# A change to a kernel

A Trainium2 kernel in raw Bass. Each change is traced through the code before it is run; then its result is given, and at the end why.

## The inputs

From the reference program:

~~~python
D_MODEL = 1024
BATCH = 1
SEQ = 512
DEPTH = 2
DEC_BATCH = 8
DEC_SEQ = 1
PAST_LEN = 1024
PAGE_SIZE = 128
N_MIXERS = 2
N_SWA_LAYERS = (DEPTH + 1) // 2
N_SSM_LAYERS = DEPTH // 2
HEAD_DIM = 64
N_HEADS = D_MODEL // HEAD_DIM
N_KV_HEADS = 4
GQA_GROUP = N_HEADS // N_KV_HEADS
WINDOW = 128
ATTN_BLOCK = WINDOW
CACHE_WIN = min(WINDOW, PAST_LEN)
PROMPT_WIN = min(WINDOW, SEQ)
SSM_GROUP = 16
N_SSM_GROUPS = D_MODEL // SSM_GROUP
SSM_STATE = 64
D_FF = 2816
CONV_W = 3
RMS_EPS = 1e-6
DT_MIN = 1e-3
DT_MAX = 1e-1
kernel_name = "swa_sink_s5_convffn_hybrid_step"
F32 = jnp.float32
~~~

The reference program's inputs, by name, type and shape:

~~~text
x_prompt: float32 [1, 512, 1024]
x_sample: float32 [8, 1, 1024]
cache_k: float32 [1, 8, 128, 4, 64]
cache_v: float32 [1, 8, 128, 4, 64]
state_ssm_re: float32 [1, 8, 64, 64]
state_ssm_im: float32 [1, 8, 64, 64]
state_conv: float32 [2, 8, 2, 5632]
norm_mix: float32 [2, 1024]
norm_ffn: float32 [2, 1024]
w_qkv: float32 [1, 1024, 1536]
w_o: float32 [1, 1024, 1024]
q_norm: float32 [1, 64]
k_norm: float32 [1, 64]
sinks: float32 [1, 16]
ssm_a_re: float32 [1, 64, 64]
ssm_a_im: float32 [1, 64, 64]
ssm_log_dt: float32 [1, 64]
ssm_b_re: float32 [1, 64, 64, 16]
ssm_b_im: float32 [1, 64, 64, 16]
ssm_c_re: float32 [1, 64, 16, 64]
ssm_c_im: float32 [1, 64, 16, 64]
ssm_d: float32 [1, 1024]
w_glu: float32 [1, 1024, 2048]
w_up: float32 [2, 1024, 5632]
conv_w: float32 [2, 3, 5632]
conv_b: float32 [2, 5632]
w_down: float32 [2, 2816, 1024]
~~~

## The kernel

This version passes the check below. Parts that the changes do not touch are left out, as marked.

~~~python
import math
from contextlib import ExitStack
import concourse.bass as bass
from concourse import mybir
ALU = mybir.AluOpType
ACT = mybir.ActivationFunctionType
AX = mybir.AxisListType
F32 = mybir.dt.float32
F32R = mybir.dt.float32r
BF16 = mybir.dt.bfloat16
P = 128
D, SEQ, NS = 1024, 512, 8
TOK = SEQ + NS
HALF = TOK // 2
KT = D // P
# ... lines 16 to 20 left out
GROUPS, GC, ST = 64, 16, 64
CH = 8
NC = SEQ // CH
GP = GROUPS // 2
JQ = 4
NJ = GP // JQ
# ... lines 27 to 30 left out
PI = math.pi
STAGES = [("qkv", "wqkv", 0, 12, KT), ("wo", "wo", 0, 8, KT)]
for _l in range(2):
    if _l:
        STAGES.append(("glu", "wglu", 0, 16, KT))
    for _h in range(2):
        STAGES.append((f"up{_l}{_h}", "wup", (_l * 2 + _h) * 2 * NPAIR, 2 * NPAIR, KT))
        STAGES.append((f"dn{_l}{_h}", "wdn", (_l * 2 + _h) * KT, KT, NPAIR))
# ... lines 39 to 54 left out
def trunk_program(nc, i, o):
    with ExitStack() as ctx:
        sems = {}
        def sem(name):
            if name not in sems:
                sems[name] = ctx.enter_context(nc.semaphore(name))
            return sems[name]
        cur = [(nc.sbuf_base + 63) // 64 * 64]
        def place(name, cols, dt=F32, at=None):
            size = (cols * (2 if dt == BF16 else 4) + 31) // 32 * 32
            off = cur[0] if at is None else at
            if at is None:
                cur[0] += size
            t = nc.alloc_sbuf_tensor_at(name, [P, cols], dt, offset=off)
            return t, off
        x, _ = place("x", KT * TOK)
        w_raw, w_hi, w_lo, w_end = [], [], [], []
        for b in range(2):
            for group, name, dt in ((w_raw, "w_raw", F32), (w_hi, "w_hi", F32R), (w_lo, "w_lo", F32R)):
                t, off = place(f"{name}{b}", NPAIR * P, dt)
                group.append(t)
                w_end.append(off + 4 * KT * P)
        hx_hi, HX = place("hx_hi", KT * TOK, F32R)
        hx_lo, _ = place("hx_lo", KT * TOK, F32R)
        hid_hi, D0 = place("hid_hi", NPAIR * TOK, F32R)
        hid_lo, _ = place("hid_lo", NPAIR * TOK, F32R)
        op_hi, _ = place("op_hi", KT * TOK, F32R, at=D0)
        op_lo, _ = place("op_lo", KT * TOK, F32R, at=D0 + 4 * KT * TOK)
        D1 = cur[0]
        XW = NC + NS + 1
        UW = NC + 2 * NS
        YW = NC + NS
        cur[0] += 4 * (GROUPS * UW + 2 * GP * XW)
        qkvT, _ = place("qkvT", 12 * TOK, at=D1)
        vtok, _ = place("vtok", NB * 256, at=D1 + 48 * TOK)
        vc, _ = place("vc", NS * 256, at=D1 + 48 * TOK + 4096)
        kc, _ = place("kc", NS * 256, at=D0 + 8 * KT * TOK)
        new_rows, _ = place("new_rows", 512, at=D0 + 8 * KT * TOK + 8192)
        probs = [place(f"probs{b}", NB * 256, at=HX + 4096 * b)[0] for b in range(6)]
        probsT = [place(f"probsT{b}", 7 * P, at=HX + 24576 + 3584 * b)[0] for b in range(2)]
        mask, _ = place("mask", 256, at=HX + 31744)
        ksT, _ = place("ksT", NS * 2 * P, at=D0 + 25088)
        s_st, _ = place("s_st", P, at=D0 + 20864)
        s_pr, _ = place("s_pr", P, at=D0 + 21376)
        s_pT, _ = place("s_pT", P, at=D0 + 21888)
        q_new, _ = place("q_new", 8 * NS, at=HX + 32768)
        qn_sq, _ = place("qn_sq", 8 * NS, at=D0 + 22400)
        kp = [place("kp0", TOK, at=D0 + 8 * KT * TOK + 10240)[0]]
        k_rms = [place(f"k_rms{b}", TOK, at=D0 + 16384 + 2080 * b)[0] for b in range(2)]
        qn_rms, _ = place("qn_rms", 8 * NS, at=D0 + 20544)
        up_row = [place(f"up_row{b}", UCOL, at=D1 + 2112 * b)[0] for b in range(2)]
        conv = [place(f"conv{b}", TOK, at=D1 + 4224 + 2112 * b)[0] for b in range(2)]
        silu_g, _ = place("silu_g", TOK, at=D1 + 8448)
        hid, _ = place("hid", TOK, at=D1 + 10560)
        toep, _ = place("toep", CH * GROUPS * GC, at=D0)
        recs = [place(f"recs{b}", JQ * 2 * P, at=D0 + 32768 + 4096 * b)[0] for b in range(2)]
        ROTS = 5
        rots = [[place(f"rot{b}_{r}", JQ * NC, at=D0 + 40960 + 2048 * b + 1024 * r if b < 2 else w_end[2 * b - 4 + r])[0]
                 for r in range(2)] for b in range(ROTS)]
        wst, _ = place("wst", GP * 2 * P, at=HX)
        yc = [place(f"yc{b}", CH * P, at=HX + 4 * CH * P * b)[0] for b in range(2)]
        u_in, _ = place("u_in", GROUPS * UW, at=D1)
        xst, _ = place("xst", GP * 2 * XW, at=D1 + 4 * GROUPS * UW)
        hg, _ = place("hg", KT * TOK, at=D1 + 4 * GROUPS * UW)
        z_hi, _ = place("z_hi", KT * TOK, F32R, at=D1)
        z_lo, _ = place("z_lo", KT * TOK, F32R, at=D1 + 4 * GROUPS * UW)
        glu_in = [place(f"glu_in{b}", TOK, at=D0 + 2112 * b)[0] for b in range(2)]
        glu_out, _ = place("glu_out", TOK, at=D0 + 4224)
        ones, _ = place("ones", P)
        head_mean, _ = place("head_mean", P)
        q_rms, _ = place("q_rms", 8 * 2 * NB)
        nq_rms, _ = place("nq_rms", 8 * 2 * NB)
        kq_gain, _ = place("kq_gain", 1)
        ident, _ = place("ident", P)
        ident16, _ = place("ident16", P, BF16)
        masks, _ = place("masks", 1024, BF16)
        gains, _ = place("gains", 4 * KT)
        qk_gain, _ = place("qk_gain", 2)
        dskip, _ = place("dskip", GROUPS)
        step_sel, _ = place("step_sel", CH)
        rstd_u, _ = place("rstd_u", UW)
        sink, _ = place("sink", HEADS)
        nsink, _ = place("nsink", HEADS)
        sink_row, _ = place("sink_row", 1)
        nsink_row, _ = place("nsink_row", 1)
        eps, _ = place("eps", 1)
        soft, _ = place("soft", 6 * 12)
        s_soft, _ = place("s_soft", 8)
        sq = [place(f"sq{b}", TOK)[0] for b in range(2)]
        sqs, SQS = place("sqs", TOK)
        kp.append(place("kp1", TOK, at=SQS)[0])
        rstd, _ = place("rstd", TOK)
        cw, _ = place("cw", 44 * 3)
        cb, _ = place("cb", 44)
        cbuf, _ = place("cbuf", 2 * 44 * NS)
        pre, _ = place("pre", 44 * NS)
        crow, _ = place("crow", 44 * 10)
        h0, _ = place("h0", 2 * GP * NS)
        ah0, _ = place("ah0", 2 * GP * NS)
        x_fin, _ = place("x_fin", 2 * GP)
        mag8, _ = place("mag8", GP)
        rec, REC = place("rec", JQ * 2 * P)
        ptmp, _ = place("ptmp", 2 * JQ * 64)
# ... lines 158 to 165 stand in the diff
        vtmp = [place(f"vtmp{b}", JQ * NC, at=REC + 2048 + 1024 * b)[0] for b in range(2)]
        sel_w = ptmp[:, 0:240]
        rstd2 = sq[0][:, 0:UW]
        resp_t = rstd[:, 0:512]
        decay = [sq[0][:, 0:JQ * NC], rstd[:, 0:JQ * NC]]
        zst = [place(f"zst{b}", 2 * JQ * NC, at=CC + 2048 * b)[0] for b in range(2)]
        prm, _ = place("prm", 16 * GP, at=D0 + 8192)
        braw, _ = place("braw", 2 * GP * GC, at=D0)
        btmp, _ = place("btmp", 2 * GP * GC, at=D0 + 4096)
        assert cur[0] <= nc.sbuf_usable_end, (cur[0], nc.sbuf_usable_end)
        ps = ctx.enter_context(nc.psum_tensor("ps", [P, 8, 512], F32))
        def scratch(name, shape):
            return nc.dram_tensor(name, shape, F32).ap()
        g_scr = scratch("g_scr", (NJ, P, JQ * 2 * P))
        c_scr = scratch("c_scr", (NJ, P, JQ * 2 * P))
        e_scr = scratch("e_scr", (NJ, P, 2 * JQ * NC))
# ... lines 182 to 196 left out
        sq_done, sqs_done = sem("sq_done"), sem("sqs_done")
# ... lines 198 to 201 left out
        ones_in, attn_in, late_in = sem("ones_in"), sem("attn_in"), sem("late_in")
# ... lines 203 to 207 left out
        def loop(eng, n, first, body):
            for k in range(first):
                body(k)
            with eng.Fori(first, n) as k:
# ... lines 212 to 218 stand in the diff
            return eng.dma_start(dst[:, CH * k:CH * (k + 1), NS:NS + NC],
                                 h3[:, CH * k:CH * (k + 1), s * NC:(s + 1) * NC])
        SPG = 5
# ... lines 222 to 227 left out
        def lowest(blk):
            return P if blk == 0 else 0
        def by_step(ap):
            return ap.rearrange("p (c s) -> p s c", s=CH)
# ... lines 232 to 234 left out
        def _(sp):
            def load_tile(stage, n, b):
# ... lines 237 to 243 left out
                src = i[w][bass.ds(at, 1)].rearrange("o p c -> (o p) c")
                sp.dma_start(w_raw[b][:, 0:kt * P], src).then_inc(w_in[b], 16)
# ... lines 246 to 251 left out
            def store(dst, src):
                sp.dma_start(dst, src).then_inc(out_done, 16)
# ... lines 254 to 282 left out
            sp.sem_inc(sem("attn_stored"), 1)
# ... lines 284 to 292 left out
            def conv_out(layer):
                sp.wait_ge(crow_done, 44 * (layer + 1))
                store(o["conv_rows"][layer], crow[:])
                store(o["conv_second"][layer], cbuf[:, 44 * NS:2 * 44 * NS])
            u3 = u_in[:].rearrange("p (g c) -> p g c", g=GROUPS)
            def u_tile(k):
                sp.wait_ge(sem(f"h_out{k % 2}"), 16 * (k // 2 + 1))
                for s in range(SPG):
                    gather(sp, k, s).then_inc(sem("u_in"), 16)
# ... lines 302 to 308 stand in the diff
            for k in range(KT):
                sp.wait_ge(sem("h_done"), k + 1)
                sp.dma_start(h_scr[k * P:(k + 1) * P, :], tiles(hg, k)).then_inc(sem(f"h_out{k % 2}"), 16)
# ... lines 312 to 315 left out
            def load_rots(j):
                if j >= ROTS:
                    sp.wait_ge(sem("x_done"), j - ROTS + 1)
                for r in range(2):
                    sp.dma_start(rots[j % ROTS][r][:], e_scr[j][:, r * JQ * NC:(r + 1) * JQ * NC]
                                 ).then_inc(sem(f"e_in{j % ROTS}"), 16)
            def load_recs(j):
                if j >= 2:
                    sp.wait_ge(sem("y_mm"), j - 1)
                sp.dma_start(recs[j % 2][:], c_scr[j]).then_inc(sem(f"c_in{j % 2}"), 16)
# ... lines 326 to 334 stand in the diff
            for h in range(2):
                sp.wait_ge(sem("rsb_full"), h + 1)
                sp.wait_ge(sem("toep_zeroed"), h + 1)
                for t in range(CH):
                    n, c = GC * (t + 1), CH * h + t
# ... lines 340 to 346 left out
            for j in range(2, NJ):
                load_recs(j)
                if j + 3 < NJ:
                    load_rots(j + 3)
            conv_out(0)
            sp.wait_ge(sem("x_fin_done"), NJ)
            sp.wait_ge(sem("v_used"), NJ)
# ... lines 354 to 368 left out
        def _(pool):
            pl = sem("pool_step")
            done = [0]
            def after(ins):
                done[0] += 1
                ins.then_inc(pl, 1)
                pool.wait_ge(pl, done[0])
            pool.dma_start(ones[:], i["ones"]).then_inc(ones_in, 16)
            for n, name in enumerate(("a_re", "a_im")):
                pool.dma_start(prm[:, n * GP:(n + 1) * GP], i[name]).then_inc(prm_in, 16)
            for e in range(2):
                pool.dma_start(prm[64 * e:64 * e + 64, 2 * GP:3 * GP],
                               i["log_dt"][e:e + 1, :].to_broadcast([64, GP])).then_inc(prm_in, 16)
            for n, name in enumerate(("b_re", "b_im")):
                pool.dma_start(braw[:, n * GP * GC:(n + 1) * GP * GC], i[name]).then_inc(prm_in, 16)
            for n, name in enumerate(("c_re", "c_im")):
                pool.dma_start(cc[:, n * GP * GC:(n + 1) * GP * GC], i[name]).then_inc(prm_in, 16)
            for n, name in enumerate(("h0_re", "h0_im")):
                pool.dma_start(h0[:, n * GP * NS:(n + 1) * GP * NS], i[name]).then_inc(prm_in, 16)
            for t, name in ((ident, "ident"), (qk_gain, "qk_gain"),
                            (ident16, "ident16"), (masks, "masks")):
                pool.dma_start(t[:], i[name]).then_inc(attn_in, 16)
            pool.dma_start(sink[:], i["sinks"].to_broadcast([P, HEADS])).then_inc(attn_in, 16)
# ... lines 392 to 395 left out
            for t, name in ((dskip, "dskip"), (step_sel, "step_sel")):
                pool.dma_start(t[:], i[name]).then_inc(late_in, 16)
            def pre_rows():
# ... lines 399 to 401 left out
                for r, out in ((0, c3[:, 0]), (1, p3)):
                    after(pool.tensor_tensor(out, c3[:, r], w3[:, :, r:r + 1].to_broadcast([P, 44, NS]),
                                             ALU.mult))
                after(pool.tensor_tensor(p3, p3, c3[:, 0], ALU.add))
                pool.sem_inc(sem("pre_done"), 1)
# ... lines 407 to 415 stand in the diff
                after(tt(o_re, t0, t1, ALU.add if conj else ALU.subtract))
# ... lines 417 to 487 stand in the diff
            pool.wait_ge(crow_done, 44)
            u3 = u_in[:].rearrange("p (g c) -> p g c", g=GROUPS)
            pool.memset(u3[:, :, 0:NS], 0.0)
            pool.memset(u3[:, :, NS + NC:UW], 0.0).then_inc(sem("u_zeroed"), 1)
            def u_tile(k):
                pool.wait_ge(sem(f"h_out{k % 2}"), 16 * (k // 2 + 1))
                for s in range(SPG, CH):
                    gather(pool, k, s).then_inc(sem("u_in_late"), 16)
                g = slice(CH * k, CH * (k + 1))
                pool.dma_start(u3[0:GC, g, 0:NS], h3[:, g, SEQ:TOK]).then_inc(sem("u_in_late"), 16)
                pool.dma_start(u3[P - GC:P, g, NS + NC:UW], h3[:, g, SEQ:TOK]).then_inc(sem("u_in_late"), 16)
            for k in range(KT - 1):
                u_tile(k)
            pool.wait_ge(units_done, BASE["glu"] + 2)
            for h in range(2):
# ... lines 503 to 517 stand in the diff
            pool.memset(x4[:, :, :, NS:NS + 1], 0.0)
            h4 = h0[:].rearrange("p (r q n) -> p r q n", r=2, q=GP)
            for ri in range(2):
                ins = pool.tensor_copy(x4[:, :, ri, 0:NS], h4[:, ri])
            ins.then_inc(sem("x_seeded"), 1)
            f3 = x_fin[:].rearrange("p (q r) -> p q r", r=2)
            for j in range(NJ):
                z = zst[j % 2][:].rearrange("p (r q c) -> p r q c", r=2, q=JQ)
                e = [t[:].rearrange("p (q c) -> p q c", q=JQ) for t in rots[j % ROTS]]
                t0 = ptmp[:, 0:JQ * 64].rearrange("p (q c) -> p q c", q=JQ)
                t1 = ptmp[:, JQ * 64:JQ * 128].rearrange("p (q c) -> p q c", q=JQ)
                out = x4[:, JQ * j:JQ * (j + 1), :, NS + 1:NS + 1 + NC]
                pool.wait_ge(sem("z_done"), j + 1)
                tt = pool.tensor_tensor
                tt(t0, z[:, 0], e[0], ALU.mult)
                after(tt(t1, z[:, 1], e[1], ALU.mult))
                after(tt(out[:, :, 0, :], t0, t1, ALU.subtract))
                tt(t0, z[:, 1], e[0], ALU.mult)
                after(tt(t1, z[:, 0], e[1], ALU.mult))
                tt(out[:, :, 1, :], t0, t1, ALU.add).then_inc(sem("x_done"), 1)
# ... lines 538 to 543 left out
        def _(act):
# ... lines 545 to 548 left out
            def norm_in(n, k, b, slots=2):
                if not (n == 0 and isinstance(k, int) and k < 2):
                    act.wait_ge(sqs_done, n * KT + k + 1 - slots)
                if n != 2:
                    act.activation(sq[b][:], tiles(x, k), ACT.Square).then_inc(sq_done, 1)
                if n in HX_NORM:
                    act.activation(tiles(hx_hi, k), tiles(x, k), ACT.Copy,
                                   scale=gains[:, bass.ds(n * KT + k, 1)]).then_inc(hx_hi_done, 1)
                if n == 2:
                    g = gains[:, bass.ds(n * KT + k, 1)]
                    act.activation(hg[:, bass.ds(k * TOK, SEQ)].rearrange("p (s c) -> p s c", s=CH),
                                   by_step(x[:, bass.ds(k * TOK, SEQ)]), ACT.Copy, scale=g)
                    act.activation(hg[:, bass.ds(k * TOK + SEQ, NS)], x[:, bass.ds(k * TOK + SEQ, NS)],
                                   ACT.Copy, scale=g).then_inc(sem("h_done"), 1)
                    act.activation(sq[b][:], tiles(x, k), ACT.Square).then_inc(sq_done, 1)
# ... lines 564 to 618 left out
            def prepare(it, b, u):
# ... lines 620 to 623 left out
                elif u == 1:
# ... lines 625 to 630 left out
                elif u == 3:
# ... lines 632 to 635 left out
                elif u >= 4:
# ... lines 637 to 641 left out
                    elif u in (6, 7):
                        keys_turned(u - 6)
                    elif u == 9:
# ... lines 645 to 654 left out
            def attn_exp(a):
                act.wait_ge(sem("maxed"), a + 1)
                low, s, r = soft_of(a)
                for blk in range(NB):
                    v = probs[a % 6][:, blk * 256 + lowest(blk):blk * 256 + 256]
                    act.activation(v, v, ACT.Exp, bias=low[:, blk:blk + 1], scale=-1.0,
                                   accum_out=s[:, blk:blk + 1])
# ... lines 662 to 714 left out
            def ffn(layer, half):
# ... lines 716 to 737 left out
                if layer == 0 and half == 0:
                    act.wait_ge(sem("attn_stored"), 1)
# ... lines 740 to 753 left out
            def responses_out(h):
                act.wait_ge(sem("resp_done"), 4 * h + 4)
# ... lines 756 to 758 left out
            def decays(j):
# ... lines 760 to 764 left out
                act.activation(decay[b].rearrange("p (q c) -> p q c", q=JQ)[:, :, 1:NC],
                               mag8[:, JQ * j:JQ * (j + 1)].rearrange("p (q o) -> p q o", o=1).to_broadcast(
                                   [P, JQ, NC - 1]), ACT.Copy).then_inc(sem("decay_made"), 1)
# ... lines 768 to 808 left out
        def _(dve):
            dv = sem("dve_step")
            done = [0]
            def after(ins):
                done[0] += 1
                ins.then_inc(dv, 1)
                dve.wait_ge(dv, done[0])
# ... lines 816 to 877 left out
            a_re, a_im, dt = pk[0], pk[1], pk[2]
# ... lines 879 to 884 left out
            def cmul(out, a_r, a_i, src, n):
                s4 = src[:].rearrange("p (r q c) -> p r q c", r=2, q=GP)
                o4 = out[:].rearrange("p (r q c) -> p r q c", r=2, q=GP)
                t4 = btmp[:, 0:2 * GP * n].rearrange("p (r q c) -> p r q c", r=2, q=GP)
                tt(t4[:, 0], s4[:, 0], a_r, ALU.mult)
                after(tt(t4[:, 1], s4[:, 1], a_i, ALU.mult))
                after(tt(o4[:, 0], t4[:, 0], t4[:, 1], ALU.subtract))
                tt(t4[:, 0], s4[:, 1], a_r, ALU.mult)
                after(tt(t4[:, 1], s4[:, 0], a_i, ALU.mult))
                after(tt(o4[:, 1], t4[:, 0], t4[:, 1], ALU.add))
            def angles():
                dve.wait_ge(prm_in, 160)
                dve.wait_ge(sem("prm_act"), 1)
                tt(pk[3], a_re, dt, ALU.mult).then_inc(sem("prm_dve"), 1)
# ... lines 899 to 1001 left out
            def masked(j, half):
                dve.wait_ge(sem(f"scored{half}"), j + 1)
                for e in range(2):
                    a = 2 * j + e
                    for blk in (2 * half, 2 * half + 1):
                        lo, c0 = lowest(blk), (blk % 2) * 256
                        n = 8 * j + 2 * blk + e
                        h = a_head(a)
                        ins = dve.tensor_tensor_reduce(
                            probs[a % 6][:, blk * 256 + lo:blk * 256 + 256],
                            ps[:, 2 * e + half, c0 + lo:c0 + 256], mask[:, lo:256],
                            nq_rms[:, n:n + 1], nsink[:, h:h + 1], ALU.add, ALU.min,
                            soft_of(a)[0][:, blk:blk + 1])
                    if half:
                        ins.then_inc(sem("maxed"), 1)
                    elif e == 1:
                        ins.then_inc(sem("first_taken"), 1)
            def weights(a):
# ... lines 1020 to 1023 left out
                for blk in range(NB):
                    v = probs[a % 6][:, blk * 256 + lowest(blk):blk * 256 + 256]
                    ins = ts(v, v, r[:, blk:blk + 1], None, ALU.mult)
# ... lines 1027 to 1080 left out
            def residual(name, n=None):
# ... lines 1082 to 1085 left out
                def work(it, b, u):
                    if n is not None:
# ... lines 1088 to 1090 left out
            def ffn(layer, half):
                hb = (2 * layer + half) * NPAIR
                if half == 0:
                    dve.wait_ge(sem("pre_done"), layer + 1)
                    if layer == 0:
                        dve.wait_ge(sem("attn_stored"), 1)
# ... lines 1097 to 1111 left out
                def work(it, b, u):
                    t = 2 * it + b + 22 * half
# ... lines 1114 to 1126 left out
                    else:
                        dve.wait_ge(silu_done, hb + it + 1)
                        dve.wait_ge(conv_done, n + 1)
                        if not (hb == 0 and isinstance(it, int) and it == 0):
                            dve.wait_ge(hid_ready, hb + it)
# ... lines 1132 to 1142 stand in the diff
                tt(v, v, rstd_u[:].rearrange("p (o c) -> p o c", o=1).to_broadcast([P, CH, UW]),
                   ALU.mult).then_inc(sem("u_ready"), 1)
            def weights_out(j):
                dve.wait_ge(sem("g_turned"), j + 1)
                dve.tensor_copy(wst[:, j * 1024 + 512:(j + 1) * 1024],
                                ps[:, turn_bank(j) + 1, :]).then_inc(sem("wst_dve"), 1)
            def responses_out(h):
                dve.wait_ge(sem("resp_turned"), h + 1)
# ... lines 1151 to 1165 stand in the diff
                    dve.wait_ge(sd_done, 3)
                    dve.reciprocal(rstd_u[:], rstd2).then_inc(rstd_done, 1)
                    dve.wait_ge(rstd_done, 3)
# ... lines 1169 to 1179 stand in the diff
                dve.wait_ge(sem("x_fin_done"), j + 1)
                c0 = j * TOK
                in_steps = "p (c b s) -> p b s c"
                tt(z_lo[:, c0:c0 + SEQ].rearrange(in_steps, b=2, s=CH // 2), turned,
                   z_hi[:, c0:c0 + SEQ].bitcast(F32).rearrange(in_steps, b=2, s=CH // 2), ALU.subtract)
                tt(z_lo[:, c0 + SEQ:c0 + TOK], ps[:, 6, 0:NS],
                   z_hi[:, c0 + SEQ:c0 + TOK].bitcast(F32), ALU.subtract).then_inc(op_ready, 1)
            a4 = ah0[:].rearrange("p (r q n) -> p r q n", r=2, q=GP)
            for j in range(NJ):
                b = j % 2
                v = [ps[:, 2 * b + ri, 0:288].rearrange("p (q c) -> p q c", q=JQ) for ri in range(2)]
# ... lines 1191 to 1195 left out
                tt(vt[0], v[0][:, :, 0:NC], e[0], ALU.mult)
                after(tt(vt[1], v[1][:, :, 0:NC], e[1], ALU.mult))
                after(tt(vr[0], vt[0], vt[1], ALU.add))
                tt(vt[0], v[1][:, :, 0:NC], e[0], ALU.mult)
                after(tt(vt[1], v[0][:, :, 0:NC], e[1], ALU.mult))
                after(tt(vr[1], vt[0], vt[1], ALU.subtract))
                for ri in range(2):
# ... lines 1203 to 1213 stand in the diff
                ins.then_inc(sem("z_done"), 1)
# ... lines 1215 to 1227 stand in the diff
                dve.wait_ge(units_done, u + 3)
                if b == 0:
                    dve.tensor_copy(halves(glu_in[0][:]), acc(0)).then_inc(evac, 1)
# ... lines 1231 to 1242 left out
        def _(pe):
# ... lines 1244 to 1260 left out
            def step_stat():
                pe.wait_ge(sqs_done, KT * 3)
                pe.wait_ge(sem("sel_made"), 1)
                for c0 in (0, NS + NC):
                    pe.matmul(ps[:, 0, c0:c0 + NS], ones[:], sqs[:, SEQ:TOK], start=True, stop=True)
                for t in range(CH):
                    at = (CH - 1 - t) * GC
                    ins = pe.matmul(ps[:, 0, NS:NS + NC], sel_w[:, at:at + P], by_step(sqs[:, 0:SEQ])[:, t],
                                    start=(t == 0), stop=(t == CH - 1))
# ... lines 1270 to 1297 left out
            def query_stat(t):
# ... lines 1299 to 1304 left out
                for blk in range(NB):
                    c0 = (t % 4) * 8 + 2 * blk
                    ins = pe.matmul(ps[:, bank, c0:c0 + 2], s[:, blk * P:(blk + 1) * P],
                              head_mean[:].rearrange("p (e c) -> p e c", e=2)[:, :, 0], start=True, stop=True)
                ins.then_inc(sem("qk_stat"), 1)
            def qt(t, c0, n, e=None):
                rows = slice(0, P) if e is None else slice(64 * e, 64 * e + 64)
                return qkvT[rows, t * TOK + c0:t * TOK + c0 + n]
            def values_turn():
# ... lines 1314 to 1316 left out
                for blk in range(NB):
                    for v in range(2):
                        c0 = (blk % 2) * 256 + v * P
                        ins = pe.transpose(ps[:, 6 + blk // 2, c0:c0 + P], qt(10 + v, blk * P, P), ident[:])
                ins.then_inc(sem("v_turned"), 1)
            def rows_turn():
                pe.wait_ge(sem("qk_normed"), 2)
                for v in range(4):
                    ins = pe.transpose(ps[0:NS, 6, v * P:(v + 1) * P], qt((10, 11, 8, 9)[v], SEQ, NS), ident[:])
                ins.then_inc(sem("rows_turned"), 1)
            def keys_turn(r):
# ... lines 1328 to 1332 left out
                for m in range(8):
                    c0 = (8 * r + m) * P
                    ins = pe.transpose(ps[:, 4 + m // 4, (m % 4) * P:(m % 4) * P + P], kc[:, c0:c0 + P], ident[:])
                ins.then_inc(sem("ks_turned"), 1)
            for u in range(12):
# ... lines 1338 to 1341 left out
                elif u in (2, 3):
                    key_stat(u - 2)
                elif u == 4:
                    values_turn()
                elif u >= 5:
# ... lines 1347 to 1351 left out
            def scores(j, half):
# ... lines 1353 to 1360 left out
                for blk in (2 * half, 2 * half + 1):
# ... lines 1362 to 1364 left out
                    for e in range(2):
                        r = slice(64 * e, 64 * e + 64)
                        ins = pe.matmul(ps[:, 2 * e + half, c1 - w:c1],
                                        qkvT[r, (4 * p + g) * TOK + blk * P:(4 * p + g) * TOK + (blk + 1) * P],
                                        kp[p][r, k0 * P:k0 * P + w], start=True, stop=True)
                ins.then_inc(sem(f"scored{half}"), 1)
# ... lines 1371 to 1382 left out
            for n in range(NS):
                for p in range(2):
                    for e in range(2):
                        r = slice(64 * e, 64 * e + 64)
# ... lines 1387 to 1390 left out
            def sample_turn(r):
                if r == 0:
                    pe.wait_ge(sem("s_st_done"), 1)
                    pe.transpose(ps[:, 7, P:2 * P], s_st[:], ident[:]).then_inc(sem("s_turned"), 1)
                else:
                    pe.wait_ge(sem("s_pr_done"), 1)
                    pe.transpose(ps[:, 7, 2 * P:3 * P], s_pr[:], ident[:]).then_inc(sem("s_pturned"), 1)
# ... lines 1398 to 1411 left out
            def turn(a):
# ... lines 1413 to 1415 left out
                elif a >= 2:
                    pe.wait_ge(sem("pT_odd"), a // 2)
                for blk in range(NB):
                    for prev in ((0,) if blk == 0 else (1, 0)):
                        slot = 2 * blk - prev
                        c0 = blk * 256 + (0 if prev else P)
                        ins = pe.transpose(ps[:, 4 + slot // 4, (slot % 4) * P:(slot % 4) * P + P],
                                           probs[a % 6][:, c0:c0 + P], ident[:])
                ins.then_inc(sem("p_turned"), 1)
            def pv(j):
# ... lines 1426 to 1430 left out
                for blk in range(NB):
                    for prev in ((0,) if blk == 0 else (1, 0)):
                        slot = 2 * blk - prev
                        for e in range(2):
                            v0 = (blk - prev) * 256 + (2 * p + e) * HD
                            ins = pe.matmul(ps[64 * e:64 * e + 64, out_bank(j), blk * P:(blk + 1) * P],
                                            vtok[:, v0:v0 + HD], probsT[e][:, slot * P:(slot + 1) * P],
                                            start=(prev == 1 or blk == 0), stop=(prev == 0))
# ... lines 1439 to 1463 left out
            def turn_tables(j):
# ... lines 1465 to 1470 left out
                for q in range(JQ):
                    for ri in range(2):
                        m = 2 * q + ri
                        ins = pe.transpose(ps[:, turn_bank(j) + m // 4, (m % 4) * P:(m % 4) * P + P],
                                           g4[:, q, ri, :], ident[:])
                ins.then_inc(sem("g_turned"), 1)
            def responses(j):
                g4 = tables(j)
                if j == 0:
                    pe.wait_ge(sem("g_in"), 16 * NJ)
                pe.wait_ge(sem("ccd_done"), j + 1)
                if j == 4:
                    pe.wait_ge(sem("resp_out"), 1)
                for ri in range(2):
                    for q in range(JQ):
                        ins = pe.matmul(ps[32 * q:32 * q + 32, 6, (j % 4) * P:(j % 4) * P + P],
                                        ccd_view(j)[:, q, ri].rearrange("p e c -> p (e c)"), g4[:, q, ri, :],
                                        start=(ri == 0), stop=(ri == 1), skip_group_check=True)
                ins.then_inc(sem("resp_done"), 1)
            def turn_responses(h):
                pe.wait_ge(sem("resp_out"), h + 1)
                if h == 1:
                    pe.wait_ge(sem("rsb_full"), 1)
                for m in range(4):
# ... lines 1495 to 1504 stand in the diff
                    pe.wait_ge(sem("v_used"), j - 1)
                for q in range(JQ):
                    gp = JQ * j + q
                    for ri in range(2):
                        for e in range(2):
                            g = 2 * gp + e
                            c0 = (gp * 2 + ri) * P + 64 * e
                            ins = pe.matmul(ps[64 * e:64 * e + 64, 2 * (j % 2) + ri, q * 72:(q + 1) * 72],
                                            wst[:, c0:c0 + 64], u_in[:, g * UW + NS:(g + 1) * UW],
                                            start=True, stop=True)
                ins.then_inc(sem("v_done"), 1)
            def outputs(j):
                if j == 0:
                    pe.wait_ge(sem("toep_in0"), 16 * CH)
                if j == NJ // 2:
                    pe.wait_ge(sem("toep_in1"), 16 * CH)
# ... lines 1521 to 1523 left out
                t3 = toep[:].rearrange("p (h t g c) -> p h t g c", h=2, t=CH, c=GC)
                def y_out(q, e):
                    return ps[0:YW, 4 + e, q * P:(q + 1) * P]
                for q in range(JQ):
                    for e in range(2):
                        g = 2 * (JQ * j + q) + e
                        pe.matmul(y_out(q, e), u_in[:, g * UW:g * UW + YW], t3[:, g // 32, :, g % 32, :],
# ... lines 1531 to 1535 left out
                for q in range(JQ):
                    for ri in range(2):
                        c0 = ((JQ * j + q) * 2 + ri) * XW
                        for e in range(2):
                            r = slice(64 * e, 64 * e + 64)
                            ins = pe.matmul(y_out(q, e), xst[r, c0:c0 + YW], c5[r, q, ri, :], start=False,
                                            stop=(ri == 1), skip_group_check=True)
                ins.then_inc(sem("y_mm"), 1)
            def turn_outputs(j):
# ... lines 1545 to 1547 left out
                for t in range(CH):
                    ins = pe.transpose(ps[:, 6 + t // 4, (t % 4) * YW:(t % 4 + 1) * YW],
                                       yc[j % 2][0:YW, t * P:(t + 1) * P], ident[0:YW, 0:YW])
                ins.then_inc(sem("z_turned"), 1)
            for j in range(NJ):
# ... lines 1553 to 1562 left out
            for j in range(NJ + 3):
                if 2 <= j < NJ:
# ... lines 1565 to 1567 left out
                if 2 <= j < NJ + 2:
# ... lines 1569 to 1574 left out
def kernel(**inputs):
# ... lines 1576 to 1596 left out
    d["ident"] = np.eye(P, dtype=f)
# ... lines 1598 to 1606 left out
    d["dskip"] = np.tile(a["ssm_d"][0].reshape(GROUPS, GC).T, (CH, 1))
    d["step_sel"] = np.kron(np.eye(CH), np.ones((GC, 1))).astype(f)
# ... lines 1609 to 1612 left out
    d["a_re"] = a["ssm_a_re"][0].reshape(GP, P).T
    d["a_im"] = a["ssm_a_im"][0].reshape(GP, P).T
    d["log_dt"] = a["ssm_log_dt"][0].reshape(GP, 2).T
    for n in ("re", "im"):
        d["b_" + n] = a["ssm_b_" + n][0].reshape(GP, P, GC).transpose(1, 0, 2).reshape(P, GP * GC)
        d["c_" + n] = a["ssm_c_" + n][0].reshape(GP, 2, GC, ST).transpose(1, 3, 0, 2).reshape(P, GP * GC)
# ... lines 1619 to 1626 left out
    arrays, ins, res = {}, {}, {}
# ... lines 1628 to 1630 left out
        ins[name] = nc.dram_tensor(f"in_{name}", v.shape, _mybir.dt.from_np(v.dtype), kind="ExternalInput").ap()
    for name, shape in outs.items():
        res[name] = nc.dram_tensor(f"out_{name}", shape, _mybir.dt.from_np(f), kind="ExternalOutput").ap()
# ... lines 1634 to 1647 left out
~~~

## The check

Each version is built for the chip and then run in the instruction-level simulator with its race detector on. The run must end, and the outputs must be finite and agree with the reference within bounds. A version can fail by a data race, a semaphore race, a deadlock, NaN or inf, wrong values, a read of memory that it has not written, or a refusal by the build. The simulator fills memory that was never written with NaN and refuses most reads of bytes that still belong to an earlier tile.

## Change 1, to the kernel above

~~~diff
--- before.py
+++ after.py
@@ -158,8 +158,10 @@
         bb, BB = place("bb", 2 * GP * GC)
         cc, CC = place("cc", 2 * GP * GC)
         NL = 9
-        pw, _ = place("pw", NL * 2 * 2 * GP)
-        ccd, _ = place("ccd", 4 * JQ * 2 * 2 * GC, at=BB)
+        pw, PW = place("pw", NL * 2 * 2 * GP)
+        ccd = [place(f"ccd{h}", 4 * JQ * 2 * 2 * GC, at=(BB, PW)[h])[0] for h in range(2)]
+        recd = [rec, place("rec1", JQ * 2 * P, at=D1 + 12672 + 16384)[0]]
+        e_all, _ = place("e_all", 2 * GP * NC, at=D1 + 12672)
         rsb = [sq[1], sqs]
         skip_d = [place(f"skip_d{h}", GROUPS * GC // 2, at=(REC, CC + 2048)[h])[0] for h in range(2)]
         vrot = [place(f"vrot{b}", JQ * NC, at=REC + 1024 * b)[0] for b in range(2)]
@@ -212,7 +214,7 @@
                 body(k)
         def ccd_view(j):
             n = JQ * 2 * 2 * GC
-            return ccd[:, (j % 4) * n:(j % 4 + 1) * n].rearrange("p (q r e c) -> p q r e c", q=JQ, r=2, e=2)
+            return ccd[j // 4][:, (j % 4) * n:(j % 4 + 1) * n].rearrange("p (q r e c) -> p q r e c", q=JQ, r=2, e=2)
         h3 = h_scr.rearrange("(g c) t -> c g t", c=GC)
         def gather(eng, k, s):
             dst = u_in[GC * s:GC * (s + 1), :].rearrange("p (g c) -> p g c", g=GROUPS)
@@ -302,7 +304,8 @@
             load_unit("dn01", 0)
             load_unit("dn01", 1)
             sp.wait_ge(units_done, BASE["dn01"] + 2)
-            sp.wait_ge(sem("g_out"), 16 * NJ)
+            for b in range(2):
+                sp.wait_ge(sem(f"g_out{b}"), 16 * NJ // 2)
             for j in range(NJ):
                 sp.dma_start(wst[:, j * 1024:(j + 1) * 1024], g_scr[j]).then_inc(sem("g_in"), 16)
             sp.wait_ge(sem("u_zeroed"), 1)
@@ -326,9 +329,9 @@
             u_tile(KT - 1)
             sp.wait_ge(units_done, BASE["glu"] + 2)
             load_unit("glu", 1)
-            sp.wait_ge(sem("c_out"), 16 * NJ)
             for b in range(2):
-                sp.wait_ge(sem(f"e_out{b}"), 16 * NJ // 2)
+                sp.wait_ge(sem(f"c_out{b}"), 16 * NJ // 2)
+            sp.wait_ge(sem("e_out"), 32)
             load_rots(0)
             load_rots(1)
             load_recs(0)
@@ -407,9 +410,12 @@
             pool.wait_ge(conv_in, 48)
             pre_rows()
             pool.wait_ge(sem("bb_done"), 1)
-            def cmul(o_re, o_im, a_re, a_im, b_re, b_im, n, conj=False):
-                t0 = ptmp[:, 0:JQ * n].rearrange("p (q n) -> p q n", q=JQ)
-                t1 = ptmp[:, JQ * 64:JQ * (64 + n)].rearrange("p (q n) -> p q n", q=JQ)
+            def cmul(o_re, o_im, a_re, a_im, b_re, b_im, conj=False, temps=None):
+                if temps is None:
+                    n = a_re.shape[2]
+                    temps = [ptmp[:, h * JQ * 64:h * JQ * 64 + JQ * n].rearrange("p (q n) -> p q n", q=JQ)
+                             for h in range(2)]
+                t0, t1 = temps
                 tt = pool.tensor_tensor
                 tt(t0, a_re, b_re, ALU.mult)
                 after(tt(t1, a_im, b_im, ALU.mult))
@@ -417,71 +423,77 @@
                 tt(t0, a_im, b_re, ALU.mult)
                 after(tt(t1, a_re, b_im, ALU.mult))
                 after(tt(o_im, t0, t1, ALU.subtract if conj else ALU.add))
-            def power(level, kind, j, n):
+            def power(level, kind, n, j=None):
                 res = []
                 for ri in range(2):
-                    at = ((level * 2 + ri) * 2 + kind) * GP + j * JQ
-                    res.append(pw[:, at:at + JQ].rearrange("p (q o) -> p q o", o=1).to_broadcast([P, JQ, n]))
+                    at, m = ((level * 2 + ri) * 2 + kind) * GP, GP
+                    if j is not None:
+                        at, m = at + j * JQ, JQ
+                    res.append(pw[:, at:at + m].rearrange("p (q o) -> p q o", o=1).to_broadcast([P, m, n]))
                 return res
-            r5 = rec[:].rearrange("p (q r s c) -> p q r s c", q=JQ, r=2, s=CH)
-            r4 = rec[:].rearrange("p (q r n) -> p q r n", q=JQ, r=2)
-            def seed(src, s, j):
+            def seed(dst, src, s, j):
                 for ri in range(2):
                     at = ri * GP * GC + j * JQ * GC
-                    ins = pool.tensor_copy(r5[:, :, ri, s, :],
+                    ins = pool.tensor_copy(dst[:].rearrange("p (q r s c) -> p q r s c", q=JQ, r=2, s=CH)[:, :, ri, s, :],
                                            src[:, at:at + JQ * GC].rearrange("p (q c) -> p q c", q=JQ))
                 after(ins)
-            def blk(ri, s, n):
-                return r4[:, :, ri, s * GC:(s + n) * GC]
+            def grow(t, lev, dst, src, n, j, conj=False):
+                r4 = t[:].rearrange("p (q r n) -> p q r n", q=JQ, r=2)
+                o, a = slice(dst * GC, (dst + n) * GC), slice(src * GC, (src + n) * GC)
+                pr, pi = power(lev, 0, n * GC, j)
+                cmul(r4[:, :, 0, o], r4[:, :, 1, o], r4[:, :, 0, a], r4[:, :, 1, a], pr, pi, conj)
             pool.wait_ge(op_ready, 9)
+            pool.wait_ge(sem("attn_stored"), 1)
             for j in range(NJ):
-                if j >= 1:
-                    pool.wait_ge(sem("g_out"), 16 * j)
-                seed(bb, CH - 1, j)
+                if j >= 2:
+                    pool.wait_ge(sem(f"g_out{j % 2}"), 16 * (j // 2))
+                t = recd[j % 2]
+                seed(t, bb, CH - 1, j)
                 for lev, dst, src, n in ((0, 6, 7, 1), (1, 4, 6, 2), (2, 0, 4, 4)):
-                    pr, pi = power(lev, 0, j, n * GC)
-                    cmul(blk(0, dst, n), blk(1, dst, n), blk(0, src, n), blk(1, src, n), pr, pi, n * GC)
-                pool.dma_start(g_scr[j], rec[:]).then_inc(sem("g_out"), 16)
+                    grow(t, lev, dst, src, n, j)
+                pool.dma_start(g_scr[j], t[:]).then_inc(sem(f"g_out{j % 2}"), 16)
             for j in range(NJ):
-                pool.wait_ge(sem("g_out"), 16 * NJ) if j == 0 else pool.wait_ge(sem("c_out"), 16 * j)
-                seed(cc, 0, j)
-                pr, pi = power(0, 0, j, GC)
-                cmul(blk(0, 1, 1), blk(1, 1, 1), blk(0, 0, 1), blk(1, 0, 1), pr, pi, GC, True)
+                if j >= 2:
+                    pool.wait_ge(sem(f"c_out{j % 2}"), 16 * (j // 2))
+                else:
+                    pool.wait_ge(sem(f"g_out{j}"), 16 * NJ // 2)
+                t = recd[j % 2]
+                seed(t, cc, 0, j)
+                grow(t, 0, 1, 0, 1, j, True)
+                r5 = t[:].rearrange("p (q r s c) -> p q r s c", q=JQ, r=2, s=CH)
                 for ri in range(2):
                     ins = pool.tensor_copy(r5[:, :, ri, 0, :], r5[:, :, ri, 1, :])
                 after(ins)
                 for lev, dst, src, n in ((0, 1, 0, 1), (1, 2, 0, 2), (2, 4, 0, 4)):
-                    pr, pi = power(lev, 0, j, n * GC)
-                    cmul(blk(0, dst, n), blk(1, dst, n), blk(0, src, n), blk(1, src, n), pr, pi,
-                         n * GC, True)
-                pool.dma_start(c_scr[j], rec[:]).then_inc(sem("c_out"), 16)
-            pool.wait_ge(sem("c_out"), 16 * NJ)
-            for j in range(NJ):
-                if j >= 2:
-                    pool.wait_ge(sem(f"e_out{j % 2}"), 16 * (j // 2))
-                e_t = rec[:, j % 2 * 2 * JQ * NC:(j % 2 + 1) * 2 * JQ * NC]
-                e4 = e_t.rearrange("p (r q c) -> p r q c", r=2, q=JQ)
-                for ri, v in enumerate(power(3, 1, j, 1)):
-                    ins = pool.tensor_copy(e4[:, ri, :, 0:1], v)
-                after(ins)
-                for lev in range(6):
-                    n = 1 << lev
-                    pr, pi = power(3 + lev, 1, j, n)
-                    cmul(e4[:, 0, :, n:2 * n], e4[:, 1, :, n:2 * n], e4[:, 0, :, 0:n],
-                         e4[:, 1, :, 0:n], pr, pi, n)
-                pool.dma_start(e_scr[j], e_t).then_inc(sem(f"e_out{j % 2}"), 16)
+                    grow(t, lev, dst, src, n, j, True)
+                pool.dma_start(c_scr[j], t[:]).then_inc(sem(f"c_out{j % 2}"), 16)
+            e4 = e_all[:].rearrange("p (r q c) -> p r q c", r=2, q=GP)
+            for ri, v in enumerate(power(3, 1, 1)):
+                ins = pool.tensor_copy(e4[:, ri, :, 0:1], v)
+            after(ins)
+            for b in range(2):
+                pool.wait_ge(sem(f"c_out{b}"), 16 * NJ // 2)
+            for lev in range(6):
+                n = 1 << lev
+                pr, pi = power(3 + lev, 1, n)
+                cmul(e4[:, 0, :, n:2 * n], e4[:, 1, :, n:2 * n], e4[:, 0, :, 0:n], e4[:, 1, :, 0:n], pr, pi,
+                     temps=[t[:, 0:GP * n].rearrange("p (q n) -> p q n", q=GP) for t in recd])
+            for ri in range(2):
+                pool.dma_start(e_scr.rearrange("j p (r n) -> r p j n", r=2)[ri],
+                               e_all[:, ri * GP * NC:(ri + 1) * GP * NC].rearrange("p (j n) -> p j n", j=NJ)
+                               ).then_inc(sem("e_out"), 16)
             def block_diagonals(j):
                 d = ccd_view(j)
-                if j >= 4:
-                    pool.wait_ge(sem("resp_done"), j - 3)
                 c4 = cc[:].rearrange("p (r q c) -> p q r c", r=2, q=GP)
                 for e in range(2):
                     r = slice(64 * e, 64 * e + 64)
                     after(pool.tensor_copy(d[r, :, :, e, :], c4[r, JQ * j:JQ * (j + 1)]))
                 pool.sem_inc(sem("ccd_done"), 1)
-            after(pool.memset(ccd[:], 0.0))
-            for j in range(4):
+            for h in range(2):
+                after(pool.memset(ccd[h][:], 0.0))
+            for j in range(NJ):
                 block_diagonals(j)
+            pool.wait_ge(sem("e_out"), 32)
             after(pool.memset(sel_w, 0.0))
             pool.memset(sel_w[:, 112:112 + GC], 1.0 / D).then_inc(sem("sel_made"), 1)
             pool.wait_ge(hid_ready, 2 * NPAIR)
@@ -503,15 +515,13 @@
                 pool.memset(toep[:, h * CH * 512:(h + 1) * CH * 512], 0.0).then_inc(sem("toep_zeroed"), 1)
                 if h == 0:
                     u_tile(KT - 1)
-                    for j in range(4, NJ):
-                        block_diagonals(j)
             x4 = xst[:].rearrange("p (q r c) -> p q r c", q=GP, r=2)
             for b in range(2):
                 pool.wait_ge(sem(f"h_out{b}"), 8 * KT)
             pool.wait_ge(sem("rstd_u_done"), 1)
             pool.wait_ge(sem("u_in"), 16 * SPG * KT)
             pool.wait_ge(sem("u_in_late"), 16 * (CH + 2 - SPG) * KT)
-            for k in range(KT // 2, KT):
+            for k in (3, 4):
                 v = u3[:, CH * k:CH * (k + 1), :]
                 pool.tensor_tensor(v, v, rstd_u[:].rearrange("p (o c) -> p o c", o=1).to_broadcast([P, CH, UW]),
                                    ALU.mult).then_inc(sem("u_ready_late"), 1)
@@ -1132,11 +1142,19 @@
                         tt(hid[:], silu_g[:], c[:], ALU.mult).then_inc(hid_prod, 1)
                 stage(f"up{layer}{half}", take, work)
                 hid_lo_of(NPAIR - 1)
+                if (layer, half) == (0, 1):
+                    dve.wait_ge(late_in, 32)
+                    dve.wait_ge(sem("ccd_done"), NJ)
+                    for h in range(2):
+                        g = slice(h * GROUPS // 2, (h + 1) * GROUPS // 2)
+                        after(tt(skip_d[h][:].rearrange("p (g c) -> p g c", c=GC),
+                                 dskip[:, g].rearrange("p (g o) -> p g o", o=1).to_broadcast([P, GROUPS // 2, GC]),
+                                 ident[:, P - GC:P].rearrange("p (o c) -> p o c", o=1).to_broadcast(
+                                     [P, GROUPS // 2, GC]), ALU.mult))
                 residual(f"dn{layer}{half}", 2 if (layer, half) == (0, 1) else None)
             residual("wo", 1)
             ffn(0, 0)
             ffn(0, 1)
-            dve.wait_ge(late_in, 32)
             u3 = u_in[:].rearrange("p (g c) -> p g c", g=GROUPS)
             def scale_u(k):
                 v = u3[:, CH * k:CH * (k + 1), :]
@@ -1151,15 +1169,6 @@
                 if h == 1:
                     dve.wait_ge(stat_done, 3)
                 tt(rsb[h][:, 0:512], ps[:, 7, :], skip_d[h][:], ALU.add).then_inc(sem("rsb_full"), 1)
-            def skip(h):
-                g = slice(h * GROUPS // 2, (h + 1) * GROUPS // 2)
-                after(tt(skip_d[h][:].rearrange("p (g c) -> p g c", c=GC),
-                         dskip[:, g].rearrange("p (g o) -> p g o", o=1).to_broadcast([P, GROUPS // 2, GC]),
-                         ident[:, P - GC:P].rearrange("p (o c) -> p o c", o=1).to_broadcast([P, GROUPS // 2, GC]),
-                         ALU.mult))
-            for b in range(2):
-                dve.wait_ge(sem(f"e_out{b}"), 16 * NJ // 2)
-            skip(0)
             for j in range(BOTH):
                 weights_out(j)
                 if j == 2:
@@ -1169,11 +1178,12 @@
                     dve.sem_inc(sem("rstd_u_done"), 1)
                     dve.memset(decay[0].rearrange("p (q c) -> p q c", q=JQ)[:, :, 0:1], 0.0
                                ).then_inc(sem("decay_zeroed"), 1)
+                if j == 3:
+                    dve.wait_ge(sem("u_in"), 16 * SPG * KT)
+                    dve.wait_ge(sem("u_in_late"), 16 * (CH + 2 - SPG) * KT)
+                    scale_u(0)
                 if j == 4:
                     responses_out(0)
-            dve.wait_ge(sem("u_in"), 16 * SPG * KT)
-            dve.wait_ge(sem("u_in_late"), 16 * (CH + 2 - SPG) * KT)
-            scale_u(0)
             scale_u(1)
             def z_part(j):
                 dve.wait_ge(sem("z_hi"), j + 1)
@@ -1203,11 +1213,11 @@
                     ins = tt(a4[:, ri, JQ * j:JQ * (j + 1), :], v[ri][:, :, NC:NC + NS],
                              a4[:, ri, JQ * j:JQ * (j + 1), :], ALU.add)
                 ins.then_inc(sem("v_used"), 1)
+                if j >= 3:
+                    z_part(j - 3)
                 if j >= 2:
                     dve.wait_ge(sem("x_done"), j - 1)
                 dve.wait_ge(sem("decay_made"), j + 1)
-                if j == 0:
-                    dve.wait_ge(sem("ccd_done"), NJ)
                 for ri in range(2):
                     ins = dve.tensor_tensor_scan(zst[b][:, ri * JQ * NC:(ri + 1) * JQ * NC], decay[b],
                                                  vrot[ri][:], 0.0, ALU.mult, ALU.add)
@@ -1215,13 +1225,11 @@
                 dve.wait_ge(sem("z_done"), j + 1)
                 if j == 0:
                     scale_u(2)
-                    skip(1)
                     responses_out(1)
                     dve.memset(decay[1].rearrange("p (q c) -> p q c", q=JQ)[:, :, 0:1], 0.0
                                ).then_inc(sem("decay_zeroed"), 1)
-                    scale_u(3)
-                if j >= 3:
-                    z_part(j - 3)
+                elif j < 4:
+                    scale_u(j + 4)
             for j in range(NJ - 3, NJ):
                 z_part(j)
             def glu(it, b, u):
@@ -1495,10 +1503,10 @@
                     ins = pe.transpose(ps[:, 7, m * P:(m + 1) * P], resp_t[:, m * P:(m + 1) * P], ident[:])
                 ins.then_inc(sem("resp_turned"), 1)
             def states_in(j):
-                if j < KT // 2:
-                    pe.wait_ge(sem("u_ready"), j + 1)
+                if j in (3, 4):
+                    pe.wait_ge(sem("u_ready_late"), j - 2)
                 else:
-                    pe.wait_ge(sem("u_ready_late"), j + 1 - KT // 2)
+                    pe.wait_ge(sem("u_ready"), j + 1 if j < 3 else j - 1)
                 pe.wait_ge(sem("wst_act"), 1 if j == 0 else NJ)
                 pe.wait_ge(sem("wst_dve"), 1 if j == 0 else BOTH)
                 if j >= 2:
~~~

### Trace

1. The hunks in order.
- Placement: `ccd` becomes two tiles, at BB and PW. `recd` is `rec` plus `rec1` at D1+29056. `e_all` sits at D1+12672.
- `ccd_view` picks `ccd[j // 4]`.
- SP waits: `g_out0/1` and `c_out0/1` at 64, `e_out` at 32.
- Pool: `cmul`, `power` and `seed` rewritten, `grow` new. Tables g and c are double-buffered, table e is built whole, and all eight block diagonals come early.
- Pool scales u tiles 3 and 4 only.
- DVE: both `skip_d` tiles are made after up01, with waits on `late_in` and `ccd_done`. The old `e_out` waits and `skip` go. `scale_u(0)` moves into j == 3, `z_part` moves earlier, and `scale_u(5..7)` is added.
- PE: the waits in `states_in` are renumbered.

2. Sizes. UW = 64+16 = 80 and XW = 73. The D1 area is 4*(5120+4672) = 39168 bytes. `e_all` holds 4096 columns, 16384 bytes, so it covers D1+12672 to D1+29056. `rec1` covers D1+29056 to D1+33152. Everything new has `at=`, so space does not grow. `ccd[1]` is 4096 bytes inside `pw`'s 1152*4 = 4608.

3. Does `e_all` or `rec1` meet FFN scratch? `hid` is at D1+10560 with 2080 bytes, ending at D1+12640, below 12672. Attention's `qkvT`, `vtok` and `vc` end at D1+37248 and do overlap. Pool first passes `pool.wait_ge(op_ready, 9)` and `pool.wait_ge(sem("attn_stored"), 1)`. ACT and DVE use the latter before they overwrite `qkvT`. The producers of these counts are left out.

4. Table g, by trips. j=0 uses `rec` and j=1 uses `rec1`. j=2 waits `g_out0` >= 16, j=3 `g_out1` >= 16, and j=7 `g_out1` >= 48. Each parity has at most one DMA in flight, so every count is unambiguous. Table c at j=0 and 1 waits 16*8//2 = 64, the full count, and from j=2 it follows the same pattern. These waits close reuse of both buffers.

5. Table e. The highest power index is ((8*2+1)*2+1)*32 = 1120, ending at 1152, the end of `pw`. For lev=5, n=32 and each temporary needs 32*32 = 1024 columns, the width of `rec`. The temporaries are first written after both `c_out` counts reach 64. The last write reaches column 63 of each q. The store splits (r, q, c) into j blocks of 256 columns, and `load_rots` reads `r * JQ * NC` from `e_scr[j]`, so the layout agrees. Two DMAs share `e_out`, but only 32 is waited for, which both must meet.

6. Is `ccd[1]` over `pw` safe? Pool reads `pw` last at lev 5, each product closed by `after`, and the memset follows. The printed lines show no later reader of `pw`. `ccd[0]` over `bb` also follows all `seed(t, bb, ...)`. Dropping the `resp_done` wait is sound, since j 4 to 7 now have their own tile.

7. `skip_d[0]` lies on `rec` and `skip_d[1]` on the upper half of `cc`. DVE writes them after `dve.wait_ge(sem("ccd_done"), NJ)`. By then the c stores have completed, the e temporaries are finished, and `cc` has been read for the last time by `block_diagonals(7)`. This closes both, and the later `zst` write at j=0 as well. Pool reaches `ccd_done` 8 without a wait on later DVE work, so there is no cycle.

8. u scaling. DVE increments `u_ready` for tiles 0, 1, 2, 5, 6, 7. PE waits 1, 2, 3 for j 0 to 2, then j-1 = 4, 5, 6 for j 5 to 7. Pool handles 3 and 4, waited as 1 and 2. DVE trips 1, 2, 3 scale tiles 5, 6, 7. `states_in(5)` also waits `v_used` >= 4, from DVE trip 3, after tile 5's scaling was issued. Counts agree.

9. Can the earlier wait for `u_in` at DVE j == 3 lock up? SP's and Pool's gathers need `h_done`, `u_zeroed` and `units_done`. SP issues `u_tile(KT - 1)` before its wait for `rsb_full`, and Pool needs only a memset first. Neither shown path needs `responses_out(0)`.

10. `z_part(j-3)` now precedes the scan of trip j. At j=3 it needs `x_fin_done` >= 1 and the turned output 0, which rest on `z_done` 1. The scans of trips 0 to 2 are already done. The PE loop body is partly left out; the shown counts reveal no cycle.

11. Who later writes over `e_all`? Two tiles do: `u_in` at D1 to D1+20480, and `hg` at D1+20480 to D1+37120. Pool's memset of `u_in` follows `pool.wait_ge(sem("e_out"), 32)`, which closes that half.

12. Is the `hg` write by ACT ordered after the e stores? The overlap is D1+20480 to D1+29056, that is `e_all` bytes 7808 to 16384, the end of the ri=0 half and all of the ri=1 half. The reader is `pool.dma_start(..., e_all[...])` with its increment on `e_out`. The writer is `act.activation(hg[...], ...)` for n == 2; k=0 and up to 4 write this range.

13. Signals that could order them. `ccd_done` reaches 8 before Pool's wait for `e_out`, since `for j in range(NJ): block_diagonals(j)` stands above it. DVE's new wait on `ccd_done` therefore shows only that the stores were issued. The Trainium skill's DMA page says data is known to have landed only at the full semaphore count, so issue on Pool is no completion.

14. Signals after the `e_out` wait: `sel_made` is consumed by PE in `step_stat`, after `sqs_done` reaches KT*3, which itself follows all norm-2 work including `hg`. `u_zeroed` goes to SP ahead of its gathers. SP's own `e_out` wait stands after `u_tile(KT - 1)`, which needs `h_done`, incremented by the `hg` writes. The removed DVE waits were after norm 2's start too. No ACT hunk exists, and the n == 2 branch waits only `sqs_done`. Some ACT and residual lines are left out, but those unchanged lines were written when `hg` overlapped no e table, and the semaphore was then named `e_out0`/`e_out1`.

15. Does `rec1` suffer likewise under `hg`? Its final use is as a Pool temporary, completed before `ccd_done`. DVE passes that before `residual("dn01")`, whose x tiles feed ACT. That part is ordered; only the DMA read of `e_all` is not.

16. Weighing. Counts, layouts, shapes and cycles close. One pair remains: Pool's e stores reading `e_all` and ACT writing `hg` over it, with no shown chain from `e_out` to ACT. In time the stores probably finish well before, so values would likely be right, but the race detector looks for order. The forecast is a data race in SBUF. Doubt remains over an unseen wait and how strictly a completed DMA is judged.

Verdict before the run: it fails with a data race (chance of passing: 44 in 100).

### Result

The version failed with a data race.

~~~text
RaceCondition: Single-core race (core 0)
WRITE(hg_110) without proper synchronization with prior op READ(e_all_158) that updates e_out to 16, but this WRITE only waited on e_out >= 0. The prior op is SDMA packets on SWDGE queue 0 (qPoolDynamic) engines 0,1,2,3,4,5,6,7,8,9,10,11,12,13,14,15 (#45 on engine 0).
Prior Instruction I-1455 :  PL DMACopy wait:S[pool_step]>=276 out=[dt.float32@e_scr_set:[[512, 128], [65536, 8], [1, 256]]] in=[dt.float32@e_all_158_set:[[4096, 128], [256, 8], [1, 256]]] queue=qPoolDynamic mode=Copy oob_is_err=True cce_op=AluOpType.bypass single_packet=False ant_dge_precooked=False  update:S[e_out]+=16
Current Instruction I-2336 : ACT Activation wait:S[sqs_done]>=15 out=[dt.float32@hg_110_set:[[4160, 128], [1, 512]]] in=[dt.float32@x_49_set:[[4160, 128], [1, 8], [8, 64]], 0, dt.float32@gains_124_set+16:[[32, 128], [1, 1]], 0] func=ActivationFunctionType.Copy 
~~~

## Trying a fix

Steps 12 to 14 found this: I-1455 is one of Pool's two stores reading `e_all` (`e_out` += 16), and I-2336 is ACT's first `hg` write, with `sqs_done` >= 15 but `e_out` >= 0. ACT needs an order after both completions, hence `e_out` >= 32 beside its writes.

~~~diff
--- before.py
+++ after.py
@@ -566,4 +566,5 @@
                                    scale=gains[:, bass.ds(n * KT + k, 1)]).then_inc(hx_hi_done, 1)
                 if n == 2:
+                    act.wait_ge(sem("e_out"), 32)
                     g = gains[:, bass.ds(n * KT + k, 1)]
                     act.activation(hg[:, bass.ds(k * TOK, SEQ)].rearrange("p (s c) -> p s c", s=CH),
~~~

Only the two e stores increment `e_out`, so 32 means both have read `e_all`, and every `hg` write follows. The wait adds no cycle visible in the printed lines: Pool issues the stores before `ccd_done`, which DVE already needs before dn01. No space or count changes. What remains is a second fault hidden behind the first, in the earlier `scale_u(0)` or `z_part` around left-out ACT and PE lines; that is a moderate risk. Chance of passing: 79 in 100.

The patched version passed the check.

The pass confirms that the added wait orders both e stores before ACT's `hg` writes and locks nothing up in the simulator; the patched version was not run on a chip. The patch cures the fault and keeps the whole change. It gives up overlap between the e stores and the `hg` writes. Moving Pool's `pool.wait_ge(sem("e_out"), 32)` above the block diagonals could also serve, through `ccd_done` and DVE, if ACT's left-out waits tie its `hg` writes to DVE's work after `ccd_done`; that was not run.

## Why change 1 failed

The Trainium skill's DMA page gives the deciding rule: only the full semaphore count shows that a DMA has completed. Before the change the e table was built in `rec`, outside `hg`, so ACT needed no order after its stores. A chip could be harmed too, because a late read would store `hg` bytes in `e_scr`; whether its timing would expose the race was not tried.

The trace in hindsight. The forecast was right. Steps 12 to 14 decided it, with the correct pair and overlap.

Step 3, "The producers of these counts are left out", is false for `attn_stored`: `sp.sem_inc(sem("attn_stored"), 1)` is printed.

Step 6, "each product closed by `after`", is loose: in `cmul` only the two t1 products carry an `after` themselves, while both `tt(t0, ...)` products have none of their own.

Step 9, "Pool needs only a memset first", is false: `pool.wait_ge(units_done, BASE["glu"] + 2)` also stands before, as that step's own list says.

Step 11, "Two tiles do", is false: `xst`, `z_hi` and `z_lo` also overlap `e_all`.

Steps 3, 10, 14 and 15 lean on left-out lines, and step 16's timing is a guess. The result settles the doubt about an unseen ACT wait.

To carry over. When a change moves a DMA's source buffer under a tile that any engine, the issuing one included, writes later, check that this writer is ordered after the DMA's full semaphore count. A `sem_inc` such as `ccd_done`, raised after issue but before that wait, does not by itself provide the order.
